# A change to a kernel

A Trainium2 kernel in raw Bass. Each change is traced through the code before it is run; then its result is given, and at the end why.

## The inputs

From the reference program:

~~~python
D_MODEL = 1024
BATCH = 1
SEQ = 256
DEPTH = 1
CHUNK = 64
Q_BLOCK = 128
D_A = D_MODEL // 2
N_A = 64
H_A = D_A // N_A
LORA_W = max(32, int(round(1.8 * D_A ** 0.5 / 32)) * 32)
LORA_A = max(32, int(round(1.8 * D_A ** 0.5 / 32)) * 32)
LORA_G = max(32, int(round(0.6 * D_A ** 0.8 / 32)) * 32)
LNX_EPS = 64e-5
D_B = D_MODEL // 2
HD_B = 64
H_B = D_B // HD_B
D_FF = ((8 * D_MODEL // 3 + 255) // 256) * 256
RMS_EPS = 1e-6
SHIFT_COLS = 3 * D_A + LORA_W + LORA_A + LORA_G
FOX_COLS = 3 * D_B + H_B
IN_COLS = SHIFT_COLS + FOX_COLS + 2 * D_MODEL
GRID_W = 64
CTX_LEN = 256
RET_HEADS = 4
RET_DK = 256
RET_DV = 512
RET_CHUNK = 128
FOURIER_GROUPS = 4
FOURIER_DG = 256
D_FF_2 = 2816
ROPE_BASE = 10000.0
EPS = 1e-6
N_MOD = 9
RET_QK = RET_HEADS * RET_DK
RET_V = RET_HEADS * RET_DV
FOURIER_W = FOURIER_GROUPS * FOURIER_DG
IN_COLS_2 = 2 * RET_QK + 2 * RET_V + FOURIER_W + 2 * D_MODEL
_drawn_inputs = setup_inputs
def setup_inputs(seed=0):
    out = dict(first_inputs(seed))
    for name, value in second_inputs(seed + 1).items():
        if name != "x":
            out[name + "_2"] = value
    return out
def setup_inputs(seed=0):
    import zlib
    import numpy as np
    out = dict(_drawn_inputs(seed))
    spreads = {}
    factors = {'rwkv_w_up': 8.0,
     'rwkv_a0': 5.093,
     'rwkv_k_k': 4.852,
     'rwkv_k_a': 3.773,
     'rwkv_lnx_g': 4.125,
     'rwkv_lnx_b': 8.0,
     'fox_q_norm': 7.586,
     'fox_k_norm': 8.0,
     'ffn2_norm': 2.987,
     'c_ctx_2': 3.62,
     'b_ada_2': 3.15,
     'norm_ffn1_2': 8.0,
     'norm_mix_2': 8.0,
     'ret_gn_w_2': 25.451,
     'norm_ffn2_2': 30.2,
     'norm_final_2': 8.094}
    for name, (base, spread) in spreads.items():
        noise = np.random.default_rng([zlib.crc32(name.encode()), seed]).standard_normal(out[name].shape)
        drawn = base * np.exp(spread * noise) if base else spread * noise
        out[name] = __import__('jax').numpy.asarray(drawn.astype(out[name].dtype))
    for name, factor in factors.items():
        out[name] = (out[name] * factor).astype(out[name].dtype)
    return out
~~~

## The kernel

This version passes the check below. Parts that the changes do not touch are left out, as marked.

~~~python
from contextlib import ExitStack
import numpy as np
import concourse.bass as bass
from concourse import mybir
F32 = mybir.dt.float32
F32R = mybir.dt.float32r
ALU = mybir.AluOpType
ACT = mybir.ActivationFunctionType
AX_X = mybir.AxisListType.X
P = 128
ROWS = 256
DM = 1024
KT = DM // P
FF = 2816
FT = FF // P
DA = 512
IT = DA // P
NH = 8
CH = 64
NC = ROWS // CH
RH, RDV = 4, 512
# ... lines 22 to 26 left out
PHASE = {}
def _phase(name, marks):
    PHASE[name] = len(MARKS)
    MARKS.extend(marks)
_phase("ffn1", FFN_MARKS)
_phase("rwkv_in", [2] * 7)
_phase("fox_qk", [2] * 4)
_phase("fox_v", [1, 2])
_phase("rwkv_proj", [4] * 2)
_phase("fox_proj", [4] * 2)
_phase("gates", [2] * 8)
_phase("out", [2] * 4)
_phase("ffn2", FFN_MARKS)
_phase("ffn3", FFN_MARKS)
# ... lines 41 to 48 stand in the diff
_phase("out2", [2] * 4)
_phase("ffn4", FFN_MARKS)
NW = len(MARKS)
MARK0 = [0]
for _m in MARKS:
    MARK0.append(MARK0[-1] + _m)
# ... lines 55 to 57 left out
ADA_AFTER = {PHASE["rwkv_in"] - 1: ADA_NB, PHASE["rwkv_proj"] - 1: ADA - ADA_NB}
# ... lines 59 to 64 left out
RAW_OF = {o: n for n, o in enumerate(ORDER)}
NU = len(ORDER)
NORM = {n: k for k, n in enumerate(("na", "nb", "nf", "nc", "nd", "ne", "ng", "nh", "ni", "nj"))}
NORM_H = {n: k for k, n in enumerate(("na", "nb", "nf", "nc", "ne", "ng", "nh", "ni"))}
STAT = {n: k for k, n in enumerate(("kk", "bon", "fq", "fk", "mu", "var"))}
PCOLS = {}
_n = 0
for _name, _w in [("n1", 8), ("nm", 8), ("mu", 14), ("w0", 4), ("a0", 4), ("kk", 4), ("ka", 4), ("rk", 4),
                  ("lnxg", 4), ("lnxb", 4), ("fb", 1), ("qn", 1), ("kn", 1), ("n2", 8), ("nf", 8),
                  ("c", 16), ("m1", 8), ("m2", 8), ("gn", 16), ("m3", 8), ("mf", 8),
# ... lines 75 to 77 left out
NPAR = _n
CCOLS = {}
_n = 0
for _name, _w in [("ident", 128), ("ones", 128), ("sel", 32), ("bc", 512), ("tmask", 128), ("lmask", 384),
                  ("l0t", 64), ("causal", 128)]:
    CCOLS[_name] = (_n, _n + _w)
    _n += _w
NCON = _n
def build(nc, stream, xin, params, consts, lora, bada, rope, dft, iota, out):
    with ExitStack() as ctx:
        sems = {}
        def S(name):
            if name not in sems:
                sems[name] = ctx.enter_context(nc.semaphore(name))
            return sems[name]
        def sb(name, shape, off, dt=F32):
            return nc.alloc_sbuf_tensor_at(name, shape, dt, offset=off)
# ... lines 95 to 100 left out
        D0 = XC0 + 16384
        CON0 = D0 + 16384
        A0 = CON0 + 9216
        B1, B2, C0 = HHI0 + 8192, HLO0 + 8192, XC0 + 8192
# ... lines 105 to 107 left out
        H_HI = sb("H_HI", [P, 2, KT, ROWS], HHI0, F32R)
        H_LO = sb("H_LO", [P, 2, KT, ROWS], HLO0, F32R)
# ... lines 110 to 136 left out
        def con(name, rows=P):
            a, b = CCOLS[name]
            return CON[0:rows, a:b]
        def par(name, i=0, n=1, rows=P):
            a = PCOLS[name][0]
            return PAR[0:rows, a + i:a + i + n]
# ... lines 143 to 171 left out
        YB = sb("YB", [P, IT, ROWS], D0 + 8192)
# ... lines 173 to 177 left out
        BKR = sb("BKR", [P, NC, DA], A0 + 40960)
        AVR = sb("AVR", [P, NC, DA], A0 + 49152)
        GT = sb("GT", [P, NC, IT, CH], A0 + 57344)
        WM = sb("WM", [CH, NC * NH, CH], C0)
        UM = sb("UM", [CH, NC, NH, CH], D0)
# ... lines 183 to 187 left out
        YB_HI = sb("YB_HI", [P, IT, ROWS], D0, F32R)
        YB_LO = sb("YB_LO", [P, IT, ROWS], D0 + 4096, F32R)
# ... lines 190 to 197 left out
        RV = sb("RV", [P, 4, RH * RDV], A0 + 16384)
# ... lines 199 to 201 left out
        RO = sb("RO", [P, 16, ROWS], D0)
        PT = sb("PT", [P, 4, ROWS], C0)
        DD = sb("DD", [P, 4, ROWS], C0 + 4096)
        T1 = sb("T1", [P, 2, ROWS], B1)
        T2 = sb("T2", [P, 2, ROWS], B1 + 2048)
        EB = sb("EB", [P, 2, ROWS], B1 + 4096)
        IOTA = sb("IOTA", [P, ROWS], B1 + 6144)
        SQ = sb("SQ", [P, 4, ROWS], B2)
        RST = sb("RST", [P, 2, ROWS], B2 + 4096)
# ... lines 211 to 222 stand in the diff
        M2_LO = sb("M2_LO", [P, KT, ROWS], A0 + 8192, F32R)
        SG2 = sb("SG2", [P, 4, ROWS], A0 + 49152)
        MT2 = sb("MT2", [P, 2, 3, ROWS], A0 + 53248)
        PS = ctx.enter_context(nc.psum_tensor("PS", [P, 8, 512], F32))
        BK8 = [PS[:, i] for i in range(8)]
# ... lines 228 to 232 left out
        psum_ready = S("psum_ready")
# ... lines 234 to 238 left out
        def split_hi(act, s, j=None, j0=0):
            if s >= NW:
                return
            u = raw(s)
            if j is None:
                act.wait_ge(landed[u % RING], 16 * (u // RING + 1))
                if s >= RING:
                    act.wait_ge(psum_ready, MARK0[s - RING + 1])
            else:
                act.wait_ge(landed[u % RING], (j - j0) * 16 + 16 * (u // RING + 1))
                act.wait_ge(psum_ready, (j - j0) * 12 + MARK0[s - RING + 1])
            nc.scalar.activation(W_HI[s % RING][:], RAW[u % RING][:], ACT.Copy).then_inc(hi_done, 1)
        def split_lo(dve, s, j=None, j0=0):
            if s >= NW:
                return
            u = raw(s)
            dve.wait_ge(hi_done, s + 1 if j is None else (j - j0) * 3 + s + 1)
            nc.vector.tensor_tensor(W_LO[s % RING][:], RAW[u % RING][:], W_HI[s % RING][:].bitcast(F32),
                                    ALU.subtract).then_inc(lo_done, 1)
        def three(acc, w_hi, w_lo, x_hi, x_lo, first, last):
            nc.tensor.matmul(acc, w_hi, x_hi, start=first, stop=False)
# ... lines 260 to 263 left out
        def _(sp):
# ... lines 265 to 268 left out
            def free_raw(u, j=None, j0=0):
# ... lines 270 to 272 left out
                if kind == "w":
                    sp.wait_ge(lo_done, n + 1 if j is None else (j - j0) * 3 + n + 1)
                else:
                    sp.wait_ge(ada_used, n + 1)
            def load(u, j=None, j0=0):
                free_raw(u, j, j0)
                src = stream[u] if j is None else \
# ... lines 280 to 295 left out
        def _(pool):
            pool.wait_ge(landed[0], 16)
            pool.dma_start(CON[:, 256:], consts[:, 256:]).then_inc(S("masks_in"), 16)
            pool.dma_start(LW[:], lora).then_inc(S("lw_in"), 16)
            pool.dma_start(MOD[:], bada).then_inc(S("bada_in"), 16)
            pool.wait_ge(psum_ready, MARK0[PHASE["fox_proj"]])
# ... lines 302 to 310 stand in the diff
                pool.dma_start(out[:, k:k + 4], NT[:, k:k + 4]).then_inc(S("stored"), 16)
            pool.wait_ge(S("stored"), 32)
        @block.tensor
        def _(pe):
            def wait_unit(s, j=None, j0=0):
                pe.wait_ge(lo_done, s + 1 if j is None else (j - j0) * 3 + s + 1)
# ... lines 317 to 324 left out
            def ffn(f, name, halves, h_name, then):
                n = halves * ROWS
                s0 = PHASE[name]
                rh = (lambda k: H_HI[:, 0:halves, k])
                rl = (lambda k: H_LO[:, 0:halves, k])
                def up(t, s, j=None, j0=0):
                    wait_unit(s, j, j0)
                    tt = f * FT + t
                    if tt >= 2:
                        pe.wait_ge(S("hid_prod"), tt - 1 if j is None else (j - j0) * 2 + tt - 1)
                    sl = s % RING
                    for w, k in ([(w, k) for k in range(KT) for w in range(2)] if t == 0 else
# ... lines 337 to 342 left out
                        if k == KT - 1:
                            last.then_inc(psum_ready, 1)
                def down(i, s, j=None, j0=0):
                    wait_unit(s, j, j0)
                    a = f * FT + 2 * i + 2
                    pe.wait_ge(S("hid_lo"), a if j is None else (j - j0) * 2 + a)
                    sl = s % RING
                    for m in range(KT):
                        d = f * 88 + i * 8 + m
                        if d >= 4:
                            pe.wait_ge(S("down_added"), d - 3 if j is None else (j - j0) * 8 + d - 3)
# ... lines 354 to 357 left out
                        last.then_inc(psum_ready, 1)
# ... lines 359 to 362 left out
                            norm_sum(then, k)
                up(0, s0)
                up(1, s0 + 1)
                with pe.Fori(1, 11) as j:
                    up(2, s0 + 2, j, 1)
# ... lines 368 to 379 stand in the diff
                                 [(w, k) for w in range(tiles) for k in range(kt)]):
                        tile = (s - s0) * tiles + w
# ... lines 382 to 388 stand in the diff
                                     rhs_hi(k), rhs_lo(k), k == 0, k == kt - 1)
                        if k == kt - 1:
# ... lines 391 to 400 stand in the diff
                                pe.wait_ge(S(out_sem), q * len(rts) + r - len(banks) + 1)
                            bank = BK8[banks[(q * len(rts) + r) % len(banks)]]
                            for k4 in range(4):
                                k = half * 4 + k4
                                sl = (s + half) % RING
                                c = k4 * 512
                                st, sp_ = (k == 0), (k == 7)
                                xh, xl = H_HI[:, h, k, r0:r0 + P], H_LO[:, h, k, r0:r0 + P]
                                wh, wl = W_HI[sl][:, c:c + 512], W_LO[sl][:, c:c + 512]
                                nc.tensor.matmul(bank[:], xh, wh, start=st, stop=False)
                                nc.tensor.matmul(bank[:], xh, wl, start=False, stop=False)
                                last = nc.tensor.matmul(bank[:], xl, wh, start=False, stop=sp_)
                            if half == 1 or r == len(rts) - 1:
                                last.then_inc(psum_ready, 1)
# ... lines 415 to 430 left out
            norm("na")
            ffn(0, "ffn1", 1, "na", "nb")
            ada(4 * ADA_NB)
            xh, xl = (lambda k: H_HI[:, 0, k]), (lambda k: H_LO[:, 0, k])
# ... lines 435 to 441 stand in the diff
            pe.wait_ge(S("lora_act"), 1)
            for i in range(IT):
                last = nc.tensor.matmul(BK8[3 + i // 2][:, (i % 2) * ROWS:(i % 2 + 1) * ROWS], LW[0:32, 0, i * P:(i + 1) * P],
                                        LOR[0:32, 0], start=True, stop=True)
# ... lines 446 to 451 left out
            pe.wait_ge(S("fv_out"), 2)
# ... lines 453 to 456 left out
            def stat(src, banks, name):
                ada(4)
                pe.wait_ge(S("stat_in"), STAT[name] + 1)
                for i in range(IT):
                    last = nc.tensor.matmul(BK8[banks][0:NH, 0:ROWS], con("sel")[:, 8 * i:8 * i + 8], src[:, i],
# ... lines 462 to 639 left out
            cols("rwkv_proj", [0, 1, 2, 3], lambda k: YA_HI[:, k], lambda k: YA_LO[:, k], ROWS, "oa_out", kt=4, tiles=4)
            pe.wait_ge(S("yb_split"), 1)
            pe.wait_ge(S("oa_out"), 8)
            cols("fox_proj", [4, 5, 6, 0], lambda k: YB_HI[:, k], lambda k: YB_LO[:, k], ROWS, "ob_out", kt=4, tiles=4)
            pe.wait_ge(S("ob_out"), 8)
            pe.wait_ge(S("mod_out"), 1)
            cols("gates", [0, 1, 2, 3], xh, xl, ROWS, "gate_out", behind={0: lambda: norm("nf", NT2)})
            cols("out", [4, 5, 6, 3], lambda k: M_HI[:, k], lambda k: M_LO[:, k], ROWS, "x_out1", first=("m_split", 0),
                 behind={2: lambda: [norm_sum("nc", k) for k in range(3)], 3: lambda: [norm_sum("nc", k) for k in range(3, KT)]})
            ffn(1, "ffn2", 1, "nc", "nd")
            norm("ne")
            ffn(2, "ffn3", 2, "ne", "ng")
            cols("ret_q", [4, 5, 6, 7], xh, xl, ROWS, "rq_out", first=("norm_h", KT * NORM_H["ng"]),
                 behind={0: lambda: norm("nh", NT3)})
# ... lines 654 to 661 stand in the diff
                        pe.wait_ge(S("pt_out"), h)
                    for kt in range(4):
                        half, k0 = kt // 2, (kt % 2) * P
                        for d in range(2):
                            last = nc.tensor.matmul(BK8[kt // 2][:, (kt % 2) * ROWS:(kt % 2 + 1) * ROWS],
                                                    RK[:, half, 2 * h + d, k0:k0 + P], RQ[:, 2 * h + d],
                                                    start=(d == 0), stop=(d == 1))
                    last.then_inc(S("rscores"), 1)
                if h >= 1:
                    pe.wait_ge(S("ro_out"), h)
# ... lines 672 to 677 stand in the diff
                        for kt in range(4):
                            last = nc.tensor.matmul(BK8[2 + i // 2][:, (i % 2) * ROWS:(i % 2 + 1) * ROWS],
                                                    RV[:, kt, h * RDV + i * P:h * RDV + (i + 1) * P], PT[:, kt],
                                                    start=(kt == 0), stop=(kt == 3))
                    last.then_inc(S("pv_done"), 1)
                if h >= 1:
                    pe.wait_ge(S("rvar_in"), h)
# ... lines 685 to 704 stand in the diff
                    if q >= 2:
                        pe.wait_ge(S("xm_out"), q - 1)
                    n = 0
                    for part in range(2):
                        for k in range(2):
                            last = nc.tensor.matmul(BK8[q % 2][:, 0:ROWS], DFT[:, k, part * 256 + t * P:part * 256 + (t + 1) * P],
# ... lines 711 to 718 stand in the diff
            cols("gates2", [2, 3, 6, 7], xh, xl, ROWS, "gate2_out")
            pe.wait_ge(S("of_out"), 8)
            cols("out2", [4, 5, 0, 1], lambda k: M2_HI[:, k], lambda k: M2_LO[:, k], ROWS, "x_out2", first=("m2_split", 0),
                 behind={2: lambda: [norm_sum("ni", k) for k in range(3)], 3: lambda: [norm_sum("ni", k) for k in range(3, KT)]})
            ffn(3, "ffn4", 1, "ni", "nj")
        @block.scalar
        def _(act):
            A = nc.scalar.activation
            def load_sqrt():
                A(DUM[:], par("one"), ACT.Sqrt)
            def square(name, half, k, sem, v, tmp=NT):
                act.wait_ge(S(sem), v)
                A(tmp[:, k], XC[:, half, k], ACT.Square).then_inc(S("norm_sq"), 1)
            def root(name):
                act.wait_ge(S("norm_ssq"), NORM[name] + 1)
                A(STD[:], NORM_BANK[name], ACT.Sqrt, scale=1.0 / DM, bias=par("epsr")).then_inc(S("norm_std"), 1)
            def round_rows(name, half, k, shift=None, tmp=NT):
                act.wait_ge(S("norm_t"), KT * NORM_H[name] + k + 1)
                if shift is None:
                    ins = A(H_HI[:, half, k], tmp[:, k], ACT.Copy)
                else:
                    ins = A(H_HI[:, half, k], tmp[:, k], ACT.Identity, bias=MOD[:, shift[0] + k, shift[1]:shift[1] + 1])
                ins.then_inc(S("norm_hi"), 1)
            def ffn(f, name, halves):
                n = halves * ROWS
                s0 = PHASE[name]
                def silu(t, mark, j=None, j0=0):
                    tt = f * FT + t
                    if tt >= 2:
                        act.wait_ge(S("hid_prod"), tt - 1 if j is None else (j - j0) * 2 + tt - 1)
                    act.wait_ge(psum_ready, mark if j is None else (j - j0) * 12 + mark)
                    A(SILU[:, t % 2, 0:n], BK8[2 * (t % 2)][:, 0:n], ACT.Silu).then_inc(S("silu"), 1)
                m0 = MARK0[s0]
                split_hi(act, s0 + 2)
                silu(0, m0 + 1)
                split_hi(act, s0 + 3)
                silu(1, m0 + 3)
                def body(j, j0, i):
                    s, m = s0 + 2 + 3 * (i - 1), m0 + 4 + 12 * (i - 1)
                    split_hi(act, s + 2, j, j0)
# ... lines 759 to 776 left out
            A(SCZ[:, MODR - 2:].rearrange("p (k n) -> p k n", n=MODR)[:, :, 0:2],
              par("c", 0, 16).rearrange("p (k n) -> p k n", n=2), ACT.Silu).then_inc(S("sc_done"), 1)
# ... lines 779 to 786 left out
            m0 = MARK0[s0]
            for t in range(14):
                if t % 2 == 0:
                    split_hi(act, s0 + t // 2 + 2)
                act.wait_ge(psum_ready, m0 + t + 1)
                A(PRE[:, t, 1:ROWS + 1], BK8[[4, 5, 6, 0][t % 4]][:, 0:ROWS], ACT.Copy).then_inc(S("pre_out"), 1)
            s0 = PHASE["fox_qk"]
            m0 = MARK0[s0]
            for t in range(8):
                if t % 2 == 0:
                    split_hi(act, s0 + t // 2 + 2)
                act.wait_ge(psum_ready, m0 + t + 1)
                A((FQ, FK)[t // 4][:, t % 4], BK8[[4, 5, 6, 0][t % 4]][:, 0:ROWS], ACT.Copy).then_inc(S("fqk_out"), 1)
            s0 = PHASE["fox_v"]
            m0 = MARK0[s0]
            split_hi(act, s0 + 2)
            split_hi(act, s0 + 3)
            for r in range(2):
                act.wait_ge(psum_ready, m0 + 2 + r)
                A(FV[:, r], BK8[1 + r], ACT.Copy).then_inc(S("fv_out"), 1)
# ... lines 807 to 818 left out
            A(GG[:], pair(0), ACT.Copy).then_inc(S("gg_done"), 1)
# ... lines 820 to 823 left out
            A(STA[:], BK8[2][0:NH, 0:ROWS], ACT.Sqrt, scale=1.0, bias=par("epsq", 0, 1, NH)).then_inc(S("fq_rt"), 1)
            act.wait_ge(S("stat_sum"), STAT["fk"] + 1)
            act.wait_ge(S("stat_bc"), STAT["fq"] + 1)
            A(STA[:], BK8[2][0:NH, 0:ROWS], ACT.Sqrt, scale=1.0 / 64, bias=par("epsr", 0, 1, NH)).then_inc(S("fk_rt"), 1)
# ... lines 828 to 830 left out
            A(F3[:], F3[:], ACT.Exp, scale=-1.0).then_inc(S("f_act"), 1)
            act.wait_ge(S("f_act"), 2)
            A(F3[:], F3[:], ACT.Ln, bias=par("one", 0, 1, NH)).then_inc(S("f_act"), 1)
            act.wait_ge(S("ls_done"), 2)
            A(PC[:], LS[:], ACT.Exp, scale=-DECAY).then_inc(S("ex"), 1)
            act.wait_ge(S("ex"), 1)
            A(LS[:], LS[:], ACT.Exp, scale=DECAY).then_inc(S("ex"), 1)
            A(TMP[:], TMP[:], ACT.Exp, scale=-DECAY).then_inc(S("ex"), 1)
            act.wait_ge(S("ar_a"), 1)
            A(AV[:, :, :, 0], AR[:, :, :, 0], ACT.Copy)
            A(AV[:, :, :, 1], RKV[:, 2].rearrange("p i (c t) -> p i c t", c=NC), ACT.Copy).then_inc(S("av_ready"), 1)
            for q in range(4):
                act.wait_ge(S("ncb"), q + 1)
                A(NCB[:, 2 * q:2 * q + 2], BK8[q % 2].rearrange("p (h n) -> p h n", h=2), ACT.Copy).then_inc(S("ncb_out"), 1)
            for h in range(NH + 2):
# ... lines 846 to 851 left out
                if 1 <= h <= NH:
# ... lines 853 to 855 left out
                    A(PRT[:, (h - 1) % 2], BK8[5 + (h - 1) % 2][:, 0:384], ACT.Copy).then_inc(S("prt_out"), 1)
                if h >= 2:
# ... lines 858 to 862 left out
                    A(YB[p0:p0 + 64, g // 2], BK8[1 + g % 2][p0:p0 + 64, 0:ROWS], ACT.Copy).then_inc(S("fo_out"), 1)
            for q in range(8):
                act.wait_ge(S("tr"), q + 1)
                A((BKR, AVR)[q % 2][:, q // 2], BK8[q % 2], ACT.Copy).then_inc(S("tr_out"), 1)
            for c in range(NC):
                act.wait_ge(S("w"), c + 1)
                A(WM[:, c * NH:(c + 1) * NH], BK8[c % 2][0:CH].rearrange("p (h n) -> p h n", h=NH), ACT.Copy).then_inc(S("w_out"), 1)
            for c in range(NC):
                act.wait_ge(S("u"), c + 1)
                A(UM[:, c], BK8[2 + c % 2][0:CH].rearrange("p (h n) -> p h n", h=NH), ACT.Copy).then_inc(S("u_out"), 1)
            act.wait_ge(S("y"), 1)
            A(YY[0:CH], pair(3)[0:CH], ACT.Copy).then_inc(S("yy_even"), 1)
            act.wait_ge(S("stat_sum"), STAT["var"] + 1)
            act.wait_ge(S("stat_bc"), STAT["mu"] + 1)
            A(STA[:], BK8[2][0:NH, 0:ROWS], ACT.Sqrt, scale=1.0 / 64, bias=par("epsl", 0, 1, NH)).then_inc(S("var_rt"), 1)
            act.wait_ge(ada_used, ADA)
            A(MROW[:], ADAP[0:MODR], ACT.Copy).then_inc(S("mod_rows"), 1)
            for name, dst, banks, sem in (("rwkv_proj", OA, [0, 1, 2, 3], "oa_out"), ("fox_proj", OB, [4, 5, 6, 0], "ob_out")):
                s0 = PHASE[name]
                m0 = MARK0[s0]
                for t in range(8):
                    if t % 4 == 0:
                        split_hi(act, s0 + t // 4 + 2)
                    act.wait_ge(psum_ready, m0 + t + 1)
                    A(dst[:, t], BK8[banks[t % 4]][:, 0:ROWS], ACT.Copy).then_inc(S(sem), 1)
# ... lines 888 to 890 left out
            def gates(name, dst, banks, out_sem, used_sem, before={}):
                s0 = PHASE[name]
                m0 = MARK0[s0]
                for t in range(16):
# ... lines 895 to 900 left out
                    act.wait_ge(psum_ready, m0 + t + 1)
                    A(dst[:, t % 4], BK8[banks[t % 4]][:, 0:ROWS], ACT.Sigmoid).then_inc(S(out_sem), 1)
# ... lines 903 to 936 left out
            s0 = PHASE["ret_q"]
            split_hi(act, s0 + 2)
            root("nh")
            split_hi(act, s0 + 3)
            for k in range(KT):
                round_rows("nh", 1, k, (24, 1), NT3)
            split_hi(act, s0 + 4)
            split_hi(act, s0 + 5)
            s0 = PHASE["ret_k"]
            for h in range(RH):
                split_hi(act, s0 + h + 2)
                for w in range(2):
                    act.wait_ge(S("rk_x"), 2 * h + w + 1)
                    A(RK[:, 1, 2 * h + w], BK8[(2 * h + w) % 4][:, ROWS:512], ACT.Copy).then_inc(S("rk_out"), 1)
            A(LG[:, 0], par("dec", 0, 8), ACT.Abs).then_inc(S("dec_a"), 1)
            act.wait_ge(S("dec_a"), 1)
            A(LG[:, 0], LG[:, 0], ACT.Exp, scale=-1.0).then_inc(S("dec_a"), 1)
            s0 = PHASE["ret_v"]
            for q in range(4):
                split_hi(act, s0 + 2 * q + 2)
                split_hi(act, s0 + 2 * q + 3)
# ... lines 958 to 963 stand in the diff
                    A(DD[:, 0:2], DD[:, 0:2], ACT.Exp)
                    for kt in range(2):
                        A(DD[:, 2 + kt], IOTA[:], ACT.Exp, scale=LG[:, 4, h:h + 1], bias=LB[:, h, kt:kt + 1])
                        last = A(EB[:, kt], IOTA[:], ACT.Exp, scale=LG[:, 3, 4 + h:5 + h], bias=LB[:, h, 2 + kt:3 + kt])
                    last.then_inc(S("d_exp"), 1)
# ... lines 969 to 974 stand in the diff
                if h >= 1:
                    act.wait_ge(S("rvar_sum"), h)
# ... lines 977 to 1004 stand in the diff
                act.wait_ge(psum_ready, MARK0[s0] + t + 1)
                A(OR[:, t], BK8[[2, 3, 6, 7][t % 4]][:, 0:ROWS], ACT.Copy).then_inc(S("or_out"), 1)
            s0 = PHASE["four_proj"]
            for t in range(8):
                if t % 2 == 0:
                    split_hi(act, s0 + t // 2 + 2)
                act.wait_ge(psum_ready, MARK0[s0] + t + 1)
                A(OF[:, t], BK8[[4, 5, 0, 1][t % 4]][:, 0:ROWS], ACT.Copy).then_inc(S("of_out"), 1)
            gates("gates2", SG2, [2, 3, 6, 7], "gate2_out", "gate2_used")
            for s in range(PHASE["out2"], PHASE["out2"] + 4):
                split_hi(act, s + 2)
# ... lines 1016 to 1027 left out
        def _(dve):
            V = nc.vector
            count = [0]
            def link(ins):
                count[0] += 1
                ins.then_inc(S("dve_link"), 1)
                dve.wait_ge(S("dve_link"), count[0])
            def scale(name, half, k, gain, dst, sem="norm_t"):
                V.scalar_tensor_tensor(out=dst[:, k], in0=XC[:, half, k], scalar=gain(k), in1=RSTD[:],
                                       op0=ALU.mult, op1=ALU.mult).then_inc(S(sem), 1)
            def rest(name, half, k, shift=None, tmp=NT):
                dve.wait_ge(S("norm_hi"), KT * NORM_H[name] + k + 1)
                hi = H_HI[:, half, k].bitcast(F32)
                if shift is None:
                    ins = V.tensor_tensor(H_LO[:, half, k], tmp[:, k], hi, ALU.subtract)
                else:
                    ins = V.scalar_tensor_tensor(out=H_LO[:, half, k], in0=tmp[:, k], scalar=MOD[:, shift[0] + k, shift[1]:shift[1] + 1],
# ... lines 1045 to 1056 left out
            def ffn(f, name, halves, gate):
                n = halves * ROWS
                s0 = PHASE[name]
                m0 = MARK0[s0]
                def hidden(t, mark, dmark, j=None, j0=0):
# ... lines 1062 to 1064 left out
                    dve.wait_ge(psum_ready, x(mark, 12))
# ... lines 1066 to 1068 left out
                    if dmark is not None:
                        dve.wait_ge(psum_ready, x(dmark, 12))
                    V.tensor_copy(HID_HI[:, t % 2, 0:n], PROD[:, t % 2, 0:n]).then_inc(S("hid_hi"), 1)
                    dve.wait_ge(S("hid_hi"), x(tt + 1, 2))
                    V.tensor_tensor(HID_LO[:, t % 2, 0:n], PROD[:, t % 2, 0:n], HID_HI[:, t % 2, 0:n].bitcast(F32),
                                    ALU.subtract).then_inc(S("hid_lo"), 1)
                def add(i, ms, mark, j=None, j0=0):
                    for m in ms:
                        d = f * 88 + 8 * i + m
                        if m == 0 and d > 0:
                            dve.wait_ge(S("down_added"), d if j is None else (j - j0) * 8 + d)
                        dve.wait_ge(psum_ready, mark + m + 1 if j is None else (j - j0) * 12 + mark + m + 1)
# ... lines 1081 to 1187 left out
            V.tensor_tensor(TMP[:], LS[:], SG[:], ALU.subtract).then_inc(S("ls_done"), 1)
# ... lines 1189 to 1229 left out
            lmask = (lambda lev: con("lmask", CH)[:, lev * CH:(lev + 1) * CH].unsqueeze(1).to_broadcast([CH, NH, CH]))
            link(V.tensor_tensor(XT[:].rearrange("p c h n -> p (c h) n"), TT[0:CH, :, :, 0:CH].rearrange("p c h n -> p (c h) n"),
                                 con("l0t", CH).unsqueeze(1).to_broadcast([CH, NC * NH, CH]), ALU.mult))
            for n in range(NC):
                dve.wait_ge(S("z"), n + 1)
                V.tensor_tensor(XM[:, n], heads(n % 2), lmask(0), ALU.mult).then_inc(S("z_out"), 1)
# ... lines 1236 to 1238 left out
            def z_mask(n):
                dve.wait_ge(S("z"), n + 1)
                V.tensor_tensor(ZM[:, n % NC], heads(n % 2), lmask(n // NC), ALU.mult).then_inc(S("z_out"), 1)
# ... lines 1242 to 1286 left out
            V.tensor_tensor(YA_LO[:], YY[:], YA_HI[:].bitcast(F32), ALU.subtract).then_inc(S("ya_split"), 1)
            link(V.tensor_copy(YB_HI[:], YB[:]))
            V.tensor_tensor(YB_LO[:], YB[:], YB_HI[:].bitcast(F32), ALU.subtract).then_inc(S("yb_split"), 1)
# ... lines 1290 to 1304 left out
            def gates(name, sg, mt, oa, ob, hi, lo, out_sem, used_sem, split_sem, oa_sem, ob_sem, behind={}):
# ... lines 1306 to 1308 left out
                for m in range(KT):
                    split_lo(dve, s0 + m + 2)
                    dve.wait_ge(S(out_sem), 2 * m + 2)
# ... lines 1312 to 1321 left out
            def out_add(name, banks, gate, sem):
                s0 = PHASE[name]
                for m in range(KT):
                    if m % 2 == 0:
                        split_lo(dve, s0 + m // 2 + 2)
                    dve.wait_ge(psum_ready, MARK0[s0] + m + 1)
# ... lines 1328 to 1335 left out
            gates("gates", SGA, MT, OA, OB, M_HI, M_LO, "gate_out", "gate_used", "m_split", "oa_out", "ob_out",
                  behind={1: lambda: [reciprocal("nf"), scale_nf(0, 2)], 2: lambda: scale_nf(2, 5),
# ... lines 1338 to 1362 left out
            s0 = PHASE["ret_q"]
            for h in range(RH):
                if h >= 2:
                    split_lo(dve, s0 + h + 2)
                dve.wait_ge(psum_ready, MARK0[s0] + 2 * h + 2)
# ... lines 1368 to 1371 left out
            s0 = PHASE["ret_k"]
            for h in range(RH):
                split_lo(dve, s0 + h + 2)
                dve.wait_ge(psum_ready, MARK0[s0] + 2 * h + 2)
                rotate(BK8[(2 * h) % 4][:, 0:ROWS], BK8[(2 * h + 1) % 4][:, 0:ROWS], RK[:, 0], h, "rk_x")
            for s in range(PHASE["ret_v"], PHASE["ret_v"] + 8):
                split_lo(dve, s + 2)
# ... lines 1379 to 1387 left out
            link(V.tensor_scalar(LG[:, 1], par("dec", 0, 8), 0.0, None, ALU.min))
            link(V.scalar_tensor_tensor(out=LG[:, 4], in0=LG[:, 2], scalar=-2.0, in1=LG[:, 1], op0=ALU.mult, op1=ALU.add))
            link(V.tensor_scalar(LG[:, 3], LG[:, 4], -1.0, None, ALU.mult))
            for h in range(RH):
                V.tensor_scalar(LB[:, h, 0:2], par("jcol", 2, 2), LG[:, 4, h:h + 1], None, ALU.mult)
                last = V.tensor_scalar(LB[:, h, 2:4], par("jcol", 4, 2), LG[:, 4, 4 + h:5 + h], None, ALU.mult)
            link(last)
            dve.wait_ge(S("iota_in"), 16)
            for kt in range(2):
                V.tensor_scalar(T1[:, kt], IOTA[:], par("jcol", kt), 0.0, ALU.subtract, ALU.max)
                last = V.tensor_scalar(T2[:, kt], IOTA[:], par("jcol", kt), 0.0, ALU.subtract, ALU.min)
            link(last)
            def decay_arg(h):
# ... lines 1401 to 1408 stand in the diff
                    for kt in range(2):
                        blk = DD[:, kt, kt * P:(kt + 1) * P]
                        last = V.tensor_tensor(blk, blk, con("ident"), ALU.add)
                    link(last)
                    dve.wait_ge(S("rscores"), h + 1)
                    if h >= 1:
                        dve.wait_ge(S("pv_done"), h)
# ... lines 1416 to 1418 left out
                if h >= 1:
                    g = h - 1
                    dve.wait_ge(S("mean_sum"), h)
                    ro = RO[:, 4 * g:4 * g + 4]
                    V.scalar_tensor_tensor(out=ro, in0=BK8[6][:, 0:ROWS].unsqueeze(1).to_broadcast([P, 4, ROWS]), scalar=-1.0 / RDV,
                                           in1=ro, op0=ALU.mult, op1=ALU.add).then_inc(S("ro_c"), 1)
# ... lines 1425 to 1450 stand in the diff
            for s in range(PHASE["ret_proj"], PHASE["ret_proj"] + 8):
                split_lo(dve, s + 2)
            for s in range(PHASE["four_proj"], PHASE["four_proj"] + 4):
                split_lo(dve, s + 2)
            gates("gates2", SG2, MT2, OR, OF, M2_HI, M2_LO, "gate2_out", "gate2_used", "m2_split", "or_out", "of_out")
# ... lines 1456 to 1459 left out
            for k in range(KT):
                scale("nj", 0, k, lambda k: par("mf", k), NT, "final")
def _tiles(w, kt=KT):
    k, c = w.shape
    return w.reshape(kt, P, c // P, P).transpose(2, 1, 0, 3).reshape(c // P, P, kt * P)
def _units(tiles, per):
    n = tiles.shape[0] // per
    return tiles.reshape(n, per, P, -1).transpose(0, 2, 1, 3).reshape(n, P, UNIT)
def _ffn_units(w1, w3, w2):
    a = np.concatenate([_tiles(w1)[:, :, None], _tiles(w3)[:, :, None]], axis=2).reshape(FT, P, UNIT)
    d = w2.reshape(FT // 2, 2, P, DM).transpose(0, 2, 1, 3).reshape(FT // 2, P, UNIT)
# ... lines 1471 to 1474 left out
def _row_units(w):
    c = w.shape[1]
    t = w.reshape(2, 4, P, c // 512, 512).transpose(3, 0, 2, 1, 4)
    return list(t.reshape(c // 512 * 2, P, UNIT))
def _gate_units(w):
    a, b = _tiles(w[:, :DM]), _tiles(w[:, DM:])
# ... lines 1481 to 1483 left out
def _stream(i):
    w = {n: np.asarray(a) for n, a in i.items()}
    win, win2 = w["w_in"][0], w["w_in_2"][0]
    z = np.zeros((DM, 64), np.float32)
    r0 = 3 * DA
    s0 = r0 + 32 + 32 + 96
    low = np.concatenate([win[:, r0:r0 + 64], z, win[:, r0 + 64:s0], win[:, s0 + 3 * DA:s0 + 3 * DA + NH],
# ... lines 1491 to 1493 left out
    out += list(_units(_tiles(win[:, s0:s0 + 2 * DA]), 2))
    out += _row_units(win[:, s0 + 2 * DA:s0 + 3 * DA])
    out += list(_units(_tiles(w["rwkv_proj"][0], 4), 4)) + list(_units(_tiles(w["fox_proj"][0], 4), 4))
    out += _gate_units(win[:, s0 + 3 * DA + NH:])
    out += list(_units(_tiles(w["w_out"][0]), 2))
    out += _ffn_units(w["ffn2_w1"][0], w["ffn2_w3"][0], w["ffn2_w2"][0])
    a, b = w["w13_ffn1_2"][0], w["w13_ffn2_2"][0]
    out += _ffn_units(a[:, :FF], a[:, FF:], w["w2_ffn1_2"][0])
    def even_odd(x):
        return x.reshape(DM, RH, P, 2).transpose(0, 1, 3, 2).reshape(DM, DM)
# ... lines 1504 to 1511 stand in the diff
    out += list(_units(_tiles(w["w_out_2"][0]), 2))
    out += _ffn_units(b[:, :FF], b[:, FF:], w["w2_ffn2_2"][0])
    ada = _row_units(w["w_ada_2"][0])
    assert len(out) == NW and len(ada) == ADA
    return np.ascontiguousarray(np.stack([out[n] if kind == "w" else ada[n] for kind, n in ORDER]))
def _params(i):
    w = {n: np.asarray(a) for n, a in i.items()}
    par = np.zeros((P, NPAR), np.float32)
    def put(name, cols):
        a, b = PCOLS[name]
        par[:, a:b] = cols
    for name, key, n in (("n1", "ffn1_norm", 8), ("nm", "mix_norm", 8), ("w0", "rwkv_w0", 4), ("a0", "rwkv_a0", 4),
                         ("kk", "rwkv_k_k", 4), ("ka", "rwkv_k_a", 4), ("rk", "rwkv_r_k", 4), ("lnxg", "rwkv_lnx_g", 4),
                         ("lnxb", "rwkv_lnx_b", 4), ("n2", "ffn2_norm", 8), ("nf", "final_norm", 8),
                         ("m1", "norm_ffn1_2", 8), ("m2", "norm_mix_2", 8), ("gn", "ret_gn_w_2", 16),
# ... lines 1527 to 1530 left out
    put("mu", _columns(np.concatenate([mu[:3 * DA + 64], z, mu[3 * DA + 64:], z[:32]]), 14))
# ... lines 1532 to 1545 left out
    return par
def _consts():
    con = np.zeros((P, NCON), np.float32)
    def put(name, x):
        a, b = CCOLS[name]
# ... lines 1551 to 1594 left out
~~~

## The check

Each version is built for the chip and then run in the instruction-level simulator with its race detector on. The run must end, and the outputs must be finite and agree with the reference within bounds. A version can fail by a data race, a semaphore race, a deadlock, NaN or inf, wrong values, a read of memory that it has not written, or a refusal by the build. The simulator fills memory that was never written with NaN and refuses most reads of bytes that still belong to an earlier tile.

## Change 1, to the kernel above

~~~diff
--- before.py
+++ after.py
@@ -41,8 +41,8 @@
 _phase("ret_q", [2] * 4)
 _phase("ret_k", [2] * 4)
 _phase("ret_v", [1, 4] * 4)
+_phase("four_in", [1, 2] * 2)
 _phase("ret_g", [2] * 8)
-_phase("four_in", [1, 2] * 2)
 _phase("ret_proj", [1] * 8)
 _phase("four_proj", [2] * 4)
 _phase("gates2", [2] * 8)
@@ -211,12 +211,12 @@
         SGG = sb("SGG", [P, 2, ROWS], B2 + 6144)
         R_HI = sb("R_HI", [P, 16, ROWS], A0 + 16384, F32R)
         R_LO = sb("R_LO", [P, 16, ROWS], A0 + 32768, F32R)
-        FX = sb("FX", [P, 2, DM], A0)
-        DFT = sb("DFT", [P, 2, 512], A0 + 8192)
+        FX = [[sb(f"FX{q}{r}", [P, 512], o) for r, o in enumerate(oo)]
+              for q, oo in enumerate(((A0 + 57344, A0 + 59392), (A0 + 61440, CON0 + CCOLS["lmask"][0] * 4)))]
+        DFT = sb("DFT", [P, 2, 512], B1)
         ZZ = sb("ZZ", [P, 2, 2, 512], A0 + 49152)
-        X_HI = sb("X_HI", [P, KT, ROWS], D0, F32R)
-        X_LO = sb("X_LO", [P, KT, ROWS], D0 + 8192, F32R)
-        FM = sb("FM", [P, 2, 2, ROWS], B2)
+        X_HI = sb("X_HI", [P, KT, ROWS], A0, F32R)
+        X_LO = sb("X_LO", [P, KT, ROWS], A0 + 8192, F32R)
         OR = sb("OR", [P, KT, ROWS], C0)
         OF = sb("OF", [P, KT, ROWS], B1)
         M2_HI = sb("M2_HI", [P, KT, ROWS], A0, F32R)
@@ -302,9 +302,9 @@
             pool.dma_start(XC[:, 1], xin[1]).then_inc(S("ctx_in"), 16)
             pool.wait_ge(S("x_out1"), 8)
             pool.dma_start(ROPE[:], rope).then_inc(S("rope_in"), 16)
-            pool.wait_ge(psum_ready, MARK0[PHASE["ret_g"]])
+            pool.wait_ge(psum_ready, MARK0[PHASE["four_in"]])
             pool.dma_start(IOTA[:], iota).then_inc(S("iota_in"), 16)
-            pool.wait_ge(S("pv_done"), RH)
+            pool.wait_ge(S("d_arg"), RH)
             pool.dma_start(DFT[:], dft).then_inc(S("dft_in"), 16)
             for k in range(0, KT, 4):
                 pool.wait_ge(S("final"), k + 4)
@@ -368,12 +368,12 @@
                     down(0, s0 + 3, j, 1)
                     up(3, s0 + 4, j, 1)
                 down(10, s0 + 32)
-            def cols(name, banks, rhs_hi, rhs_lo, n, out_sem, kt=KT, tiles=2, first=None, behind=None):
+            def cols(name, banks, rhs_hi, rhs_lo, n, out_sem, kt=KT, tiles=2, first=None, behind=None, only=None):
                 s0 = PHASE[name]
                 units = [s for s in range(s0, NW) if s < s0 + {"rwkv_in": 7, "fox_qk": 4, "rwkv_proj": 2, "fox_proj": 2,
                          "gates": 8, "out": 4, "ret_k": 4, "ret_q": 4, "ret_g": 8, "ret_proj": 8, "four_proj": 4,
                          "gates2": 8, "out2": 4}[name]]
-                for s in units:
+                for s in units if only is None else [s0 + only]:
                     wait_unit(s)
                     turns = s == s0 and first is not None
                     for w, k in ([(w, k) for k in range(kt) for w in range(tiles)] if turns else
@@ -382,7 +382,7 @@
                         if k == 0 and tile >= len(banks):
                             pe.wait_ge(S(out_sem), tile - len(banks) + 1)
                         if turns and w == 0:
-                            pe.wait_ge(S(first[0]), first[1] + k + 1)
+                            pe.wait_ge(S(first[0]), first[1] + k + 1 if kt == KT else first[1] + k // 4 + 1)
                         c = (w * kt + k) * P
                         sl = s % RING
                         last = three(BK8[banks[tile % len(banks)]][:, 0:n], W_HI[sl][:, c:c + P], W_LO[sl][:, c:c + P],
@@ -391,10 +391,12 @@
                             last.then_inc(psum_ready, 1)
                     if behind is not None and s - s0 in behind:
                         behind[s - s0]()
-            def rows(name, chunk, n_chunks, rts, banks, out_sem, k0):
+            def rows(name, n_chunks, rts, banks, out_sem, only=None):
                 for q in range(n_chunks):
                     s = PHASE[name] + 2 * q
                     for half in range(2):
+                        if only is not None and 2 * q + half != only:
+                            continue
                         wait_unit(s + half)
                         for r, (h, r0) in enumerate(rts):
                             if half == 0 and (q * len(rts) + r) >= len(banks):
@@ -435,7 +437,7 @@
             cols("rwkv_in", [4, 5, 6, 0], xh, xl, ROWS, "pre_out", first=("norm_h", KT * NORM_H["nb"]))
             pe.wait_ge(S("pre_out"), 14)
             cols("fox_qk", [4, 5, 6, 0], xh, xl, ROWS, "fqk_out")
-            rows("fox_v", DA, 1, [(0, 0), (0, P)], [1, 2], "fv_out", 0)
+            rows("fox_v", 1, [(0, 0), (0, P)], [1, 2], "fv_out")
             pe.wait_ge(S("fqk_out"), 8)
             pe.wait_ge(S("lw_in"), 16)
             pe.wait_ge(S("masks_in"), 16)
@@ -654,8 +656,15 @@
             cols("ret_k", [0, 1, 2, 3], lambda k: H_HI[:, :, k], lambda k: H_LO[:, :, k], 512, "rk_out", first=("norm_h", KT * NORM_H["nh"]))
             pe.wait_ge(S("rq_out"), 8)
             pe.wait_ge(S("rk_out"), 8)
-            rows("ret_v", 512, 4, [(0, 0), (0, P), (1, 0), (1, P)], [4, 5, 6, 7, 0, 1, 2, 3], "rv_out", 0)
+            rows("ret_v", 4, [(0, 0), (0, P), (1, 0), (1, P)], [4, 5, 6, 7, 0, 1, 2, 3], "rv_out")
             pe.wait_ge(S("rv_out"), 16)
+            def beside(n):
+                if n < 4:
+                    rows("four_in", 2, [(0, 0), (0, P)], [4, 5], "fx_out", only=n)
+                else:
+                    if n == 4:
+                        pe.wait_ge(S("fx_out"), 4)
+                    cols("ret_g", [4, 5], xh, xl, ROWS, "rg_out", only=n - 4)
             for h in range(RH + 1):
                 if h < RH:
                     if h >= 1:
@@ -672,6 +681,7 @@
                     for i in range(4):
                         last = nc.tensor.matmul(BK8[6][:, 0:ROWS], con("ones"), RO[:, 4 * (h - 1) + i], start=(i == 0), stop=(i == 3))
                     last.then_inc(S("mean_sum"), 1)
+                beside(2 * h)
                 if h < RH:
                     pe.wait_ge(S("pt_out"), h + 1)
                     for i in range(4):
@@ -685,20 +695,20 @@
                     for i in range(4):
                         last = nc.tensor.matmul(BK8[7][:, 0:ROWS], con("ones"), SQ[:, i], start=(i == 0), stop=(i == 3))
                     last.then_inc(S("rvar_sum"), 1)
-            pe.wait_ge(S("rn_done"), RH)
-            cols("ret_g", [4, 5, 6, 0], xh, xl, ROWS, "rg_out")
-            pe.wait_ge(S("rg_out"), 16)
-            rows("four_in", 512, 2, [(0, 0), (0, P)], [0, 1, 2, 3], "fx_out", 0)
+                beside(2 * h + 1)
             pe.wait_ge(S("dft_in"), 16)
-            pe.wait_ge(S("fx_out"), 4)
+            pe.wait_ge(S("rvar_rt"), RH)
             for g in range(4):
                 for t in range(2):
                     q = 2 * g + t
                     if q >= 2:
                         pe.wait_ge(S("zz_out"), q - 1)
                     for k in range(2):
-                        last = nc.tensor.matmul(BK8[4 + q % 2][:], FX[:, k, q * P:(q + 1) * P], DFT[:, k], start=(k == 0), stop=(k == 1))
+                        last = nc.tensor.matmul(BK8[6 + q % 2][:], FX[q // 4][k][:, q % 4 * P:(q % 4 + 1) * P], DFT[:, k],
+                                                start=(k == 0), stop=(k == 1))
                     last.then_inc(S("zz"), 1)
+                if g < 2:
+                    beside(10 + g)
                 pe.wait_ge(S("zz_out"), 2 * g + 2)
                 for t in range(2):
                     q = 2 * g + t
@@ -711,8 +721,8 @@
                                                     ZZ[:, g % 2, k, part * ROWS:(part + 1) * ROWS], start=(n == 0), stop=(n == 3))
                             n += 1
                     last.then_inc(S("xm"), 1)
-            pe.wait_ge(S("r_split"), 16)
-            cols("ret_proj", [2, 3, 6, 7], lambda k: R_HI[:, k], lambda k: R_LO[:, k], ROWS, "or_out", kt=16, tiles=1)
+            cols("ret_proj", [2, 3, 6, 7], lambda k: R_HI[:, k], lambda k: R_LO[:, k], ROWS, "or_out", kt=16, tiles=1,
+                 first=("r_split", 0))
             pe.wait_ge(S("xm_out"), 8)
             pe.wait_ge(S("or_out"), 8)
             cols("four_proj", [4, 5, 0, 1], lambda k: X_HI[:, k], lambda k: X_LO[:, k], ROWS, "of_out")
@@ -958,6 +968,18 @@
                 for r in range(4):
                     act.wait_ge(psum_ready, MARK0[s0 + 2 * q + 1] + r + 1)
                     A(RV[:, r, 512 * q:512 * (q + 1)], BK8[[4, 5, 6, 7, 0, 1, 2, 3][(4 * q + r) % 8]], ACT.Copy).then_inc(S("rv_out"), 1)
+            def beside(n):
+                split_hi(act, PHASE["four_in"] + n + 2)
+                if n < 4:
+                    for r in range(2 if n % 2 else 0):
+                        act.wait_ge(psum_ready, MARK0[PHASE["four_in"] + n] + r + 1)
+                        A(FX[n // 2][r][:], BK8[4 + r], ACT.Copy).then_inc(S("fx_out"), 1)
+                    return
+                for t in (2 * n - 8, 2 * n - 7):
+                    if t >= 2:
+                        act.wait_ge(S("rg_used"), t - 1)
+                    act.wait_ge(psum_ready, MARK0[PHASE["ret_g"]] + t + 1)
+                    A(SGG[:, t % 2], BK8[4 + t % 2][:, 0:ROWS], ACT.Silu).then_inc(S("rg_out"), 1)
             for h in range(RH + 1):
                 if h < RH:
                     act.wait_ge(S("d_arg"), h + 1)
@@ -969,6 +991,7 @@
                 if h >= 1:
                     act.wait_ge(S("ro_c"), h)
                     A(SQ[:], RO[:, 4 * (h - 1):4 * h], ACT.Square).then_inc(S("rvar_in"), 1)
+                beside(2 * h)
                 if h < RH:
                     act.wait_ge(S("pv_done"), h + 1)
                     A(RO[:, 4 * h:4 * h + 4], pair(2), ACT.Copy).then_inc(S("ro_out"), 1)
@@ -977,28 +1000,15 @@
                     if h >= 2:
                         act.wait_ge(S("rn_rec"), h - 1)
                     A(RST[:, 0], BK8[7][:, 0:ROWS], ACT.Sqrt, scale=1.0 / RDV, bias=par("epsr")).then_inc(S("rvar_rt"), 1)
-            s0 = PHASE["ret_g"]
-            m0 = MARK0[s0]
-            for t in range(16):
-                if t % 2 == 0:
-                    split_hi(act, s0 + t // 2 + 2)
-                if t >= 2:
-                    act.wait_ge(S("rg_used"), t - 1)
-                act.wait_ge(psum_ready, m0 + t + 1)
-                A(SGG[:, t % 2], BK8[[4, 5, 6, 0][t % 4]][:, 0:ROWS], ACT.Silu).then_inc(S("rg_out"), 1)
-            s0 = PHASE["four_in"]
-            for q in range(2):
-                split_hi(act, s0 + 2 * q + 2)
-                split_hi(act, s0 + 2 * q + 3)
-                for r in range(2):
-                    act.wait_ge(psum_ready, MARK0[s0 + 2 * q + 1] + r + 1)
-                    A(FX[:, r, 512 * q:512 * (q + 1)], BK8[2 * q + r], ACT.Copy).then_inc(S("fx_out"), 1)
+                beside(2 * h + 1)
             for q in range(8):
                 act.wait_ge(S("zz"), q + 1)
                 if q >= 4:
                     act.wait_ge(S("xm"), 2 * (q // 2) - 2)
-                A(ZZ[:, (q // 2) % 2, q % 2, 0:ROWS], BK8[4 + q % 2][:, 0:ROWS], ACT.Copy)
-                A(ZZ[:, (q // 2) % 2, q % 2, ROWS:512], BK8[4 + q % 2][:, ROWS:512], ACT.Copy, scale=-1.0).then_inc(S("zz_out"), 1)
+                A(ZZ[:, (q // 2) % 2, q % 2, 0:ROWS], BK8[6 + q % 2][:, 0:ROWS], ACT.Copy)
+                A(ZZ[:, (q // 2) % 2, q % 2, ROWS:512], BK8[6 + q % 2][:, ROWS:512], ACT.Copy, scale=-1.0).then_inc(S("zz_out"), 1)
+                if q in (1, 3):
+                    beside(10 + q // 2)
             s0 = PHASE["ret_proj"]
             for t in range(8):
                 split_hi(act, s0 + t + 2)
@@ -1401,8 +1411,22 @@
                 link(V.tensor_scalar(DD[:, 0:2], T1[:], LG[:, 4, h:h + 1], None, ALU.mult))
                 V.scalar_tensor_tensor(out=DD[:, 0:2], in0=T2[:], scalar=LG[:, 3, 4 + h:5 + h], in1=DD[:, 0:2],
                                        op0=ALU.mult, op1=ALU.add).then_inc(S("d_arg"), 1)
+            def r_split(h):
+                t = slice(4 * h, 4 * h + 4)
+                link(V.tensor_copy(R_HI[:, t], RO[:, t]))
+                V.tensor_tensor(R_LO[:, t], RO[:, t], R_HI[:, t].bitcast(F32), ALU.subtract).then_inc(S("r_split"), 1)
+            def beside(n):
+                split_lo(dve, PHASE["four_in"] + n + 2)
+            def gate_out(n):
+                if n < 4:
+                    return
+                for t in (2 * n - 8, 2 * n - 7):
+                    dve.wait_ge(S("rg_out"), t + 1)
+                    V.scalar_tensor_tensor(out=RO[:, t], in0=SGG[:, t % 2], scalar=par("gn", t), in1=RO[:, t],
+                                           op0=ALU.mult, op1=ALU.mult).then_inc(S("rg_used"), 1)
             decay_arg(0)
             for h in range(RH + 1):
+                beside(2 * h)
                 if h < RH:
                     dve.wait_ge(S("d_exp"), h + 1)
                     V.tensor_tensor(DD[:, 2:4], DD[:, 2:4], EB[:], ALU.add)
@@ -1425,26 +1449,31 @@
                     dve.wait_ge(S("ro_c"), h)
                 if h < RH - 1:
                     decay_arg(h + 1)
+                gate_out(2 * h)
+                if h == RH:
+                    dve.wait_ge(S("pv_done"), RH)
+                    dve.wait_ge(S("rg_used"), 8)
+                    r_split(0)
+                    r_split(1)
+                beside(2 * h + 1)
                 if h >= 1:
                     dve.wait_ge(S("rvar_rt"), h)
                     V.reciprocal(RST[:, 1], RST[:, 0]).then_inc(S("rn_rec"), 1)
                     dve.wait_ge(S("rn_rec"), h)
                     V.tensor_tensor(ro, ro, RST[:, 1].unsqueeze(1).to_broadcast([P, 4, ROWS]), ALU.mult).then_inc(S("rn_done"), 1)
-            dve.wait_ge(S("rn_done"), RH)
-            s0 = PHASE["ret_g"]
-            for t in range(16):
-                if t % 2 == 0:
-                    split_lo(dve, s0 + t // 2 + 2)
-                dve.wait_ge(S("rg_out"), t + 1)
-                V.scalar_tensor_tensor(out=RO[:, t], in0=SGG[:, t % 2], scalar=par("gn", t), in1=RO[:, t],
-                                       op0=ALU.mult, op1=ALU.mult).then_inc(S("rg_used"), 1)
-                dve.wait_ge(S("rg_used"), t + 1)
-                link(V.tensor_copy(R_HI[:, t], RO[:, t]))
-                V.tensor_tensor(R_LO[:, t], RO[:, t], R_HI[:, t].bitcast(F32), ALU.subtract).then_inc(S("r_split"), 1)
-            for s in range(PHASE["four_in"], PHASE["four_in"] + 4):
-                split_lo(dve, s + 2)
-            dve.wait_ge(S("r_split"), 16)
+                    dve.wait_ge(S("rn_done"), h)
+                gate_out(2 * h + 1)
+            dve.wait_ge(S("rg_used"), 12)
+            r_split(2)
+            beside(10)
             for q in range(8):
+                if q in (0, 2):
+                    gate_out(10 + q // 2)
+                    if q == 0:
+                        beside(11)
+                    else:
+                        dve.wait_ge(S("rg_used"), 16)
+                        r_split(3)
                 dve.wait_ge(S("xm"), q + 1)
                 link(V.tensor_copy(X_HI[:, q], BK8[q % 2][:, 0:ROWS]))
                 V.tensor_tensor(X_LO[:, q], BK8[q % 2][:, 0:ROWS], X_HI[:, q].bitcast(F32), ALU.subtract).then_inc(S("xm_out"), 1)
@@ -1504,8 +1533,8 @@
     out += list(_units(_tiles(even_odd(win2[:, :DM])), 2))
     out += list(_units(_tiles(even_odd(win2[:, DM:2 * DM])), 2))
     out += _row_units(win2[:, 2 * DM:4 * DM])
+    out += _row_units(win2[:, 6 * DM:7 * DM])
     out += list(_units(_tiles(win2[:, 4 * DM:6 * DM]), 2))
-    out += _row_units(win2[:, 6 * DM:7 * DM])
     out += list(_tiles(w["p_ret_2"][0], 16))
     out += list(_units(_tiles(w["p_four_2"][0]), 2))
     out += _gate_units(win2[:, 7 * DM:])
~~~

### Trace

1. Hunks in order.
- The phases swap: four_in takes marks [1,2]*2 before ret_g.
- Buffers: FX becomes four 2048-byte tiles (A0+57344, A0+59392, A0+61440, and CON at lmask). DFT moves to B1, X_HI/X_LO to A0 and A0+8192, and FM goes.
- Pool: the IOTA wait becomes MARK0 of four_in; the DFT wait becomes d_arg >= 4.
- cols gains `only` and a k//4 form of the `first` wait. rows loses arguments and gains `only`.
- PE: `beside(n)` puts four_in and ret_g units on banks 4 and 5 inside the head loop, while zz moves to banks 6 and 7. ret_proj waits on r_split piecewise.
- ACT: `beside(n)` holds split_hi plus the FX copy or the SGG Silu. The old ret_g and four_in loops go.
- DVE: `beside` (split_lo), `gate_out` and `r_split` are placed through the loop.
- _stream: the four_in rows precede the ret_g tiles.

2. Stream against phases. `_row_units(win2[:, 6 * DM:7 * DM])` gives 2*2 = 4 units, now before ret_g's 8, as in PHASE. Write F for PHASE["four_in"]; ret_g starts at F+4 and ret_proj at F+12. `beside(n)` on PE consumes unit F+n for n = 0..11. Both split helpers handle F+n+2, so F+2..F+13. The ret_v loops end at ret_v+9 = F+1. ret_proj continues at F+14. Each unit is split once, and the counts close.

3. Marks. rows with only=0 gives one increment at r=1; only=1 gives two. That matches [1,2], and ACT's FX waits MARK0[F+1]+1 and +2 match. For q=1, half=0, PE waits fx_out >= 1 and then 2, which the q=0 copies supply. ret_g tile 2 waits rg_out >= 1. Closed.

4. Buffers. Does DFT at B1 (4096 bytes) overwrite live data? It covers T1 (B1..+2048) and T2 (+2048..+4096), not EB or IOTA. Their last reader is decay_arg(3), whose final instruction increments d_arg to 4, and its first instruction is linked. Pool waits `S("d_arg"), RH`, which closes it. FX[1][1] starts at CON column 928 and spans 512 columns, up to 1440: lmask, l0t and half of causal. The loop reads `con("ident")` and `con("ones")`, columns 0..255, and these stay intact. The occupants of A0+57344..63488 are partly in left-out lines.

5. R_HI/R_LO overlay RV (A0+16384..49152). r_split(0) follows `dve.wait_ge(S("pv_done"), RH)`, so every RV read is complete. gate_out(4) at h=2 touches RO tiles 0 and 1, normalised at h=1; gate_out(8) at h=4 touches tiles 8 and 9, normalised at h=3; gate_out(10) touches 12 and 13 after the h=4 normalisation. Closed. For ret_proj, k=0..3 waits r_split >= 1 and k=12..15 waits 4, with one increment per head group. Closed.

6. Banks in the loop: scores use 0 and 1, pv 2 and 3, mean 6, rvar 7, beside 4 and 5. They are disjoint. zz on 6 and 7 waits rvar_rt >= 4, which covers ACT's last read of bank 7. DVE's last read of bank 6 produces ro_c 4, on which ACT waits before that same rvar_rt increment. Closed.

7. Can the three engines get through head 0?
- ACT at h=0: d_arg >= 1 comes from decay_arg(0), d_exp becomes 1, and beside(0) issues split_hi(F+2). The W ring has three slots if the *3 strides of the ffn loop are its length, so this needs the marks up to MARK0[F], meaning ret_v is finished.
- DVE at h=0: beside(0) is split_lo(F+2), needing hi_done >= F+3, which that split_hi gives. The PT work and decay_arg(1) follow.
- PE at h=0: scores(0), unit F, pv(0) after pt_out 1, unit F+1. Units F and F+1 were split in the ret_v loops.
- ACT then copies RO (ro_out 1), issues split_hi(F+3), and copies FX[0] after unit F+1. hi_done is now F+4.
- DVE beside(1) needs hi_done >= F+4 and passes.

Head 0 completes.

8. Head 1. DVE's loop body opens with the added `beside(2 * h)`, so n=2 and split_lo(F+4): `dve.wait_ge(hi_done, s + 1 ...)` asks for hi_done >= F+5. The count is F+4 after head 0. The next increment can come only from ACT's split_hi(F+4).

9. Where does ACT issue split_hi(F+4)? In its h=1 trip the order is: wait d_arg >= 2 (supplied by decay_arg(1) in DVE's h=0 trip), the exps giving d_exp 2, `act.wait_ge(S("ro_c"), h)` with h=1, the SQ square, and only then `beside(2 * h)`. So split_hi(F+4) sits behind ro_c >= 1.

10. Who raises ro_c to 1? The DVE instruction `V.scalar_tensor_tensor(out=ro, in0=BK8[6]...).then_inc(S("ro_c"), 1)`, under `if h >= 1`, first reached at h=1. It is after that trip's `beside(2)`, after d_exp and rscores, and after mean_sum >= 1. Could the DVE pass its wait and reach it? The wait belongs to DVE's own stream and blocks all that follows. The Trainium skill's PSUM page says the VectorE and ScalarE queues are strict FIFO, so neither engine overtakes its wait.

11. Could another increment open the cycle? hi_done is incremented in split_hi, once per unit. ACT's h=0 besides cover F+2 and F+3, and the preceding ret_v loop ends at F+1. The DVE value s+1 is absolute, and no surplus exists in the printed lines. PE cannot help: it can finish scores(1) and mean(0) and reach unit F+2, but it increments neither hi_done nor ro_c. In the old code no split_lo stood in the head loop, so the ro_c handshake was free of this edge.

12. Remaining order at h=4: DVE's beside(8) would meet the same pattern, since ACT's beside(8) is behind ro_c 4 and that comes later in DVE's h=4 trip. The fault recurs for every h >= 1.

13. Weighing. The copies, marks, banks and overlays checked above close as far as printed; the unseen tiles near A0+57344 remain unchecked. The certain fault, on every schedule, is the cycle at h=1: DVE waits for hi_done F+5, which ACT withholds until ro_c 1, which DVE would issue only after that wait. The forecast is a deadlock in the retention head loop, before any output is stored.

Verdict before the run: it deadlocks (chance of passing: 3 in 100).

### Result

The version deadlocked.

~~~text
DeadlockException: Deadlock detected!
simulate(): machine quiescent with 45 timeline(s) still parked — deadlock:
  core 0 I-10373: parked on SemWait { wait: SyncWait { sync_type: semaphore, id: 104, ant_name: Some("hi_done"), wait_mode: sem_ge_imm, wait_value: Some(149), wait_reg: None }, receive_overhead_ns: 7 }
  core 0 I-10903: parked on SemWait { wait: SyncWait { sync_type: semaphore, id: 105, ant_name: Some("lo_done"), wait_mode: sem_ge_reg, wait_value: None, wait_reg: Some("SP_tmp_355") }, receive_overhead_ns: 0 }
  core 0 I-390: parked on SemWait { wait: SyncWait { sync_type: semaphore, id: 118, ant_name: Some("d_arg"), wait_mode: sem_ge_imm, wait_value: Some(4), wait_reg: None }, receive_overhead_ns: 8 }
  core 0 I-5232: parked on SemWait { wait: SyncWait { sync_type: semaphore, id: 191, ant_name: Some("pt_out"), wait_mode: sem_ge_imm, wait_value: Some(2), wait_reg: None }, receive_overhead_ns: 29 }
[cut]
~~~

## Trying a fix

Steps 8 to 12 found this fault. The message's I-10373 waits for hi_done 149, step 8's F+5, so F is 144; lo_done, d_arg 4 and pt_out 2 wait behind it. A repair must put each even `split_lo` after its trip's ro_c increment; one move covers every head.

~~~diff
--- before.py
+++ after.py
@@ -1427,5 +1427,4 @@
             decay_arg(0)
             for h in range(RH + 1):
-                beside(2 * h)
                 if h < RH:
                     dve.wait_ge(S("d_exp"), h + 1)
@@ -1450,4 +1449,5 @@
                 if h < RH - 1:
                     decay_arg(h + 1)
+                beside(2 * h)
                 gate_out(2 * h)
                 if h == RH:
~~~

DVE now raises ro_c to h before it waits for hi_done F+2h+3, so ACT can reach its matching split. PE needs unit F+2h+2 only in the next trip, so the later `split_lo` still precedes its use. Counts do not change, and the handshakes of units F+10 and F+11 also close. The remaining risk is a hidden overlap of the new FX, X_HI or DFT addresses with tiles in left-out lines. Chance of passing: 77 in 100.

The patched version passed the check.

The run confirms that the head loop now completes and that the new buffer addresses pass the check; the patched version was not run on a chip. It cures the fault. "A repair must" is too strong: ACT's even `split_hi` could instead move ahead of `act.wait_ge(S("ro_c"), h)`. At h=0 the trip has no `ro_c` increment, and there the move only gives up a low split placed ahead of the `d_exp` wait.

## Why change 1 failed

The deciding rule comes from the code: an engine's wait blocks every later instruction in its own stream, so a wait whose supply depends on one of those instructions is never met. Before the change, no `split_lo` stood in DVE's head loop, and the `ro_c` handshake ran free of the weight splits.

A chip would hang too (not run). Each engine has one instruction stream, and the Trainium skill's page "Debugging Trainium Hangs" names an unsatisfiable set of semaphore waits as a cause of hangs.

The trace in hindsight. The forecast of a deadlock was right and by the real cause. Steps 8 to 10 decided it and hold.

Step 7 left the ring length conditional: "The W ring has three slots if the *3 strides of the ffn loop are its length". RING is not printed, and the stride of 3 is also the number of units per trip of the ffn loop. The finding does not depend on it.

The unseen occupants near A0+57344, left open in steps 4 and 13, were not settled by the deadlock. The patched version keeps that placement, and the check accepted it.

To carry over. When a two-engine split (ACT high part, DVE low part) is moved into a loop that already exchanges semaphores, place each wait against that handshake: the DVE half must not precede, in its own stream, the increment that ACT needs before issuing the matching half. Trace the second trip, because guards such as `if h >= 1` hide the cycle in the first.
